# A change to a kernel

A Trainium2 kernel in Tile for eight cores. Each change is traced through the code before it is run; then its result is given, and at the end why.

## The inputs

From the reference program:

~~~python
D_MODEL = 1024
BATCH = 1
SEQ = 512
DEPTH = 1
HGRN_HEADS = 8
HGRN_DK = 128
HGRN_DV = 128
HGRN_WIDTH = HGRN_HEADS * HGRN_DK
HGRN_CHUNK = 64
CONV_CH = D_MODEL // 2
CONV_WIDTH = 31
N_EXPERTS = 16
N_GROUPS = 4
EXPERTS_PER_GROUP = N_EXPERTS // N_GROUPS
TOP_K = 2
EXPERT_FF = 512
IN_COLS = 4 * HGRN_WIDTH + 2 * CONV_CH + 2 * D_MODEL
EPS = 1e-6
kernel_name = "hgrn2_conformer_gated_moe_adaln"
_drawn_inputs = setup_float32
def setup_float32(seed: int = 0) -> dict:
    key = jax.random.key(0)
    ks = jax.random.split(key, 24)
    f32 = jnp.float32
    def nrm(k, shape, scale):
        return jax.random.normal(k, shape, f32) * scale
    H_DV = HGRN_HEADS * HGRN_DV
    return {
        "x": nrm(ks[0], (BATCH, SEQ, D_MODEL), 1.0),
        "c": nrm(ks[1], (BATCH, D_MODEL), 1.0),
        "w_ada": nrm(ks[2], (DEPTH, D_MODEL, 6 * D_MODEL), 0.5 * D_MODEL ** -0.5),
        "b_ada": nrm(ks[3], (DEPTH, 6 * D_MODEL), 0.02),
        "norm_mix_g": 1.0 + nrm(ks[4], (DEPTH, D_MODEL), 0.02),
        "w_in": nrm(ks[5], (DEPTH, D_MODEL, IN_COLS), D_MODEL ** -0.5),
        "hgrn_lb_logits": nrm(ks[6], (DEPTH, HGRN_WIDTH), 0.5),
        "hgrn_onorm_g": 1.0 + nrm(ks[7], (DEPTH, HGRN_HEADS, HGRN_DV), 0.02),
        "w_o_hgrn": nrm(ks[8], (DEPTH, H_DV, D_MODEL), H_DV ** -0.5),
        "conv_w": nrm(ks[9], (DEPTH, CONV_WIDTH, CONV_CH), CONV_WIDTH ** -0.5),
        "conv_b": nrm(ks[10], (DEPTH, CONV_CH), 0.02),
        "conv_ln_g": 1.0 + nrm(ks[11], (DEPTH, CONV_CH), 0.02),
        "conv_ln_b": nrm(ks[12], (DEPTH, CONV_CH), 0.02),
        "w_o_conv": nrm(ks[13], (DEPTH, CONV_CH, D_MODEL), CONV_CH ** -0.5),
        "w_out": nrm(ks[14], (DEPTH, D_MODEL, D_MODEL), D_MODEL ** -0.5),
        "norm_ffn_g": 1.0 + nrm(ks[15], (DEPTH, D_MODEL), 0.02),
        "w_router": nrm(ks[16], (D_MODEL, N_EXPERTS), D_MODEL ** -0.5),
        "router_bias": nrm(ks[17], (N_EXPERTS,), 0.01),
        "w_gate_e": nrm(ks[18], (DEPTH, N_EXPERTS, D_MODEL, EXPERT_FF), D_MODEL ** -0.5),
        "w_up_e": nrm(ks[19], (DEPTH, N_EXPERTS, D_MODEL, EXPERT_FF), D_MODEL ** -0.5),
        "w_down_e": nrm(ks[20], (DEPTH, N_EXPERTS, EXPERT_FF, D_MODEL), EXPERT_FF ** -0.5),
        "final_norm_g": 1.0 + nrm(ks[21], (D_MODEL,), 0.02),
    }
def setup_float32(seed=0):
    import zlib
    import numpy as np
    out = dict(_drawn_inputs(seed))
    spreads = {}
    factors = {'norm_mix_g': 4.899,
     'hgrn_onorm_g': 22.958,
     'conv_b': 34.136,
     'conv_ln_g': 51.424,
     'conv_ln_b': 64.0,
     'final_norm_g': 7.608,
     'norm_ffn_g': 8.0,
     'router_bias': 8.0}
    for name, (base, spread) in spreads.items():
        noise = np.random.default_rng([zlib.crc32(name.encode()), seed]).standard_normal(out[name].shape)
        drawn = base * np.exp(spread * noise) if base else spread * noise
        out[name] = __import__('jax').numpy.asarray(drawn.astype(out[name].dtype))
    for name, factor in factors.items():
        out[name] = (out[name] * factor).astype(out[name].dtype)
    return out
def setup_inputs():
    return {k: jnp.asarray(v).astype(jnp.bfloat16) for k, v in setup_float32(0).items()}
~~~

## The kernel

This version passes the check below.

~~~python
import numpy as np
from concourse import mybir
import concourse.bass as bass
BF = mybir.dt.bfloat16
F16 = mybir.dt.float16
F32 = mybir.dt.float32
FR = mybir.dt.float32r
AF = mybir.ActivationFunctionType
OP = mybir.AluOpType
AX = mybir.AxisListType
GROUPS = [list(range(8))]
EPS = 1e-6
def input_shard_spec():
    return {}
def _consts():
    u = np.arange(128)[:, None]
    t = np.arange(128)[None, :]
    mats = [(u == t)]
    for h in (2, 4, 8, 16, 32, 64):
        r = (t // (2 * h)) * 2 * h + h - 1
        mats.append(((t > r) & (u > r) & (u <= t)) | ((t <= r) & (u > t) & (u <= r)))
    mats.append(u <= t)
    mats.append(u > t)
    mats.append(np.ones((128, 128), bool))
    masks = [(u == t)]
    for h in (1, 2, 4, 8, 16, 32, 64):
        m = (u // (2 * h) == t // (2 * h)) & (u % (2 * h) < h) & (t % (2 * h) >= h)
        masks.append(m[:, (np.arange(128) % (2 * h)) >= h])
    id2 = (u % 64) == np.arange(64)[None, :]
    mats = np.concatenate(mats, 1)
    masks = np.concatenate(masks, 1)
    return mats.astype(np.float16), masks.astype(np.float16), id2.astype(np.float16)
def kernel(tc, ins, outs):
    ET = mybir.EngineType
    sb_cm = tc.sbuf_pool(name="sb", bufs=1)
    wk2_cm = tc.sbuf_pool(name="wk2", bufs=2)
    ps_cm = tc.psum_pool(name="ps", bufs=1)
    with sb_cm as sb, wk2_cm as wk2, ps_cm as ps:
        with tc.manual_schedule(engines={ET.PE, ET.Activation, ET.DVE, ET.SP, ET.Pool}):
            _body(tc, ins, outs, sb, wk2, ps)
def _body(tc, ins, outs, sb, wk2, ps):
    nc = tc.nc
    ET = mybir.EngineType
    V, A, G, PE, SP = nc.vector, nc.scalar, nc.gpsimd, nc.tensor, nc.sync
    out = outs[0]
    mats_np, masks_np, id2_np = _consts()
    mats_d = nc.inline_tensor(mats_np, name="c_mats")
    masks_d = nc.inline_tensor(masks_np, name="c_masks")
    id2_d = nc.inline_tensor(id2_np, name="c_id2")
    hg_cm = tc.sbuf_pool(name="hg", bufs=1)
    hg = hg_cm.__enter__()
    NB = {"F": 3, "D": 2, "S": 2, "O": 1}
    def bank(tag, dtype=F32, shape=(128, 512)):
        return ps.tile(list(shape), dtype, name="bank" + tag, tag="bank" + tag, bufs=NB[tag])
    bulk = []
    def ld(o, i, paced=True, depth=2):
        ins_ = SP.dma_start(out=o, in_=i)
        if paced:
            if len(bulk) >= depth:
                tc.add_manual_dep(ins_.ins, bulk[-depth].ins.name,
                                  mybir.DependencyInfo(mybir.DependencyClass.Sync, mybir.DependencyReason.DATA),
                                  reason="pace")
            bulk.append(ins_)
        return ins_
    win, w_ada, x = ins["w_in"], ins["w_ada"], ins["x"]
    xt = sb.tile([128, 4, 1024], BF, name="xt")
    for j in range(2):
        A.dma_start(out=xt[:, j], in_=x[0, j * 128 : (j + 1) * 128, :])
    crow = sb.tile([16, 128], BF, name="crow")
    SP.dma_start(out=crow[0:8, :], in_=ins["c"][0].rearrange("(k f) -> k f", f=128))
    SP.dma_start(out=crow[8:16, :], in_=ins["norm_mix_g"][0].rearrange("(k f) -> k f", f=128))
    pid = SP.partition_id()
    bada1 = sb.tile([1, 256], BF, name="bada1")
    SP.dma_start(out=bada1[:], in_=ins["b_ada"][0:1, bass.ds(pid * 256, 256)])
    wada1 = sb.tile([128, 8, 256], BF, name="wada1")
    SP.dma_start(out=wada1[:], in_=w_ada[0, :, bass.ds(pid * 256, 256)].rearrange("(k p) c -> p k c", p=128))
    W = sb.tile([128, 8, 7, 128], BF, name="W")
    def ldw(slot, col, n=128, off=0, **kw):
        ld(W[:, :, slot, off : off + n],
           win[0, :, bass.ds(pid * n + col, n)].rearrange("(k p) c -> p k c", p=128), **kw)
    for j in range(2, 4):
        SP.dma_start(out=xt[:, j], in_=x[0, j * 128 : (j + 1) * 128, :])
    rows = sb.tile([32, 128], BF, name="rows")
    rowon = sb.tile([1, 128], BF, name="rowon")
    rows2 = sb.tile([33, 128], BF, name="rows2")
    G.memset(rows2[:], 0.0)
    rows3 = sb.tile([16, 64], BF, name="rows3")
    mats = sb.tile([128, 10, 128], F16, name="mats")
    masks = hg.tile([128, 576], F16, name="masks")
    id2 = sb.tile([128, 64], F16, name="id2")
    ldw(0, 1024)
    ldw(1, 2048)
    for dup in range(2):
        SP.dma_start(out=rows2[0:31, dup * 64 : dup * 64 + 64], in_=ins["conv_w"][0, :, bass.ds(pid * 64, 64)])
    SP.dma_start(out=rows2[32:33, 0:64], in_=ins["conv_b"][0:1, bass.ds(pid * 64, 64)])
    SP.dma_start(out=rows2[32:33, 64:128], in_=ins["conv_b"][0:1, bass.ds(pid * 64, 64)])
    SP.dma_start(out=id2[:], in_=id2_d[:, :])
    ldw(2, 0)
    ld(mats[:], mats_d[:, :].rearrange("p (m t) -> p m t", t=128))
    ldw(6, 4096, 64)
    ldw(6, 4608, 64, 64)
    ld(masks[:], masks_d[:, :])
    ldw(3, 3072)
    SP.dma_start(out=rowon[:], in_=ins["hgrn_onorm_g"][0, bass.ds(pid, 1), :])
    SP.dma_start(out=rows3[0:8, :], in_=ins["conv_ln_g"][0].rearrange("(k f) -> k f", f=64))
    SP.dma_start(out=rows3[8:16, :], in_=ins["conv_ln_b"][0].rearrange("(k f) -> k f", f=64))
    ldw(4, 5120)
    ldw(5, 6144)
    bada2 = sb.tile([1, 512], BF, name="bada2")
    SP.dma_start(out=bada2[:], in_=ins["b_ada"][0:1, bass.ds(pid * 512 + 2048, 512)])
    SP.dma_start(out=rows[0:8, :], in_=ins["norm_ffn_g"][0].rearrange("(k f) -> k f", f=128))
    SP.dma_start(out=rows[8:16, :], in_=ins["final_norm_g"].rearrange("(k f) -> k f", f=128))
    wada2 = sb.tile([128, 8, 512], BF, name="wada2")
    for h in range(2):
        ld(wada2[:, h * 4 : h * 4 + 4], w_ada[0, h * 512 : h * 512 + 512, bass.ds(pid * 512 + 2048, 512)].rearrange("(k p) c -> p k c", p=128))
    A.preload_act_table_set("natural_log_exp_and_others")
    onesb = sb.tile([128, 128], BF, name="onesb")
    V.memset(onesb[:], 1.0)
    eps_t = sb.tile([128, 2], F32, name="eps_t")
    V.memset(eps_t[:, 0:1], EPS)
    V.memset(eps_t[:, 1:2], 512 * EPS)
    ones = sb.tile([128, 128], F16, name="ones")
    V.memset(ones[:], 1.0)
    identb_t = sb.tile([128, 128], BF, name="identb")
    G.affine_select(identb_t[:], onesb[:], pattern=[[-1, 128]], compare_op=OP.is_equal, fill=0.0, base=0, channel_multiplier=1)
    identb = identb_t[:]
    ident_t = sb.tile([128, 128], F16, name="ident")
    G.affine_select(ident_t[:], ones[:], pattern=[[-1, 128]], compare_op=OP.is_equal, fill=0.0, base=0, channel_multiplier=1)
    ident = ident_t[:]
    U = hg.tile([128, 272], F16, name="U")
    G.memset(U[:], 0.0)
    onem = sb.tile([64, 64], FR, name="onem")
    G.memset(onem[:].bitcast(F32), -1.0 / 512)
    pr = bank("F", BF, (128, 16))
    PE.transpose(pr[:], crow[:], identb[0:16, 0:16])
    ce = sb.tile([128, 8], F32, name="ce")
    A.activation(ce[:], pr[:, 0:8], AF.Exp, scale=-1.0)
    V.tensor_scalar_add(ce[:], ce[:], 1.0)
    V.reciprocal(ce[:], ce[:])
    cact = sb.tile([128, 8], F16, name="cact")
    V.tensor_tensor(cact[:], pr[:, 0:8], ce[:], OP.mult)
    gmix = sb.tile([128, 8], F32, name="gmix")
    V.tensor_copy(gmix[:], pr[:, 8:16])
    def matvec(wt, btile, n):
        p = bank("F", F32, (128, n))
        for j in range(n):
            for k in range(8):
                PE.matmul(p[:, j : j + 1], lhsT=wt[:, k, j * 128 : (j + 1) * 128], rhs=cact[:, k : k + 1],
                          start=(k == 0), stop=False)
            PE.matmul(p[:, j : j + 1], lhsT=btile[0:1, j * 128 : (j + 1) * 128], rhs=ones[0:1, 0:1],
                      start=False, stop=True)
        return p
    m1s = sb.tile([128, 2], F32, name="m1s")
    m1 = sb.tile([128, 8, 2], F32, name="m1")
    m2 = sb.tile([128, 8, 4], F32, name="m2")
    uo = sb.tile([64, 8, 2, 32], FR, name="uo")
    oo = sb.tile([128, 8, 64], F16, name="oo")
    gates = sb.tile([128, 2, 8, 64], F32, name="gates")
    class Block:
        def __init__(self, outs_, n):
            self.cm = tc.collective(replica_groups=GROUPS, shared_outs=outs_, sems=n)
            self.cc = self.cm.__enter__()
            self.n = 0
        def __call__(self, dst, src, **how):
            r = self.cc.sems[self.n]
            self.n += 1
            inc = self.cc.remote_dma_broadcast_einops(dst, src, remote_sem=r, **how)
            self.cc.wait_inc(r, inc, acquire=[dst])
        def close(self):
            self.cm.__exit__(None, None, None)
    xchg = Block([m1[:], uo[:], oo[:], gates[:], m2[:]], 7)
    ss = sb.tile([128, 4], F32, name="ss")
    lr = sb.tile([128, 4], F32, name="lr")
    rx = sb.tile([128, 4], F32, name="rx")
    rxh = sb.tile([128, 4], BF, name="rxh")
    rxl = sb.tile([128, 4], F32, name="rxl")
    dg = hg.tile([128, 4, 2, 128], BF, name="dg")
    hT = sb.tile([128, 8, 512], FR, name="hT")
    def stat(j):
        junk = hg.tile([128, 1024], BF, name="junk", tag="junk", bufs=2)
        if j % 2 == 0:
            A.activation(junk[:], xt[:, j], AF.Square, accum_out=ss[:, j : j + 1])
        else:
            V.scalar_tensor_tensor(junk[:], xt[:, j], 1.0, xt[:, j], OP.mult, OP.mult, accum_out=ss[:, j : j + 1])
    def rstd(jp):
        c2 = slice(2 * jp, 2 * jp + 2)
        A.activation(lr[:, c2], ss[:, c2], AF.Ln, scale=1.0 / 1024, bias=eps_t[:, 0:1])
        A.activation(rx[:, c2], lr[:, c2], AF.Exp, scale=-0.5)
        V.tensor_copy(rxh[:, c2], rx[:, c2])
        V.tensor_tensor(rxl[:, c2], rx[:, c2], rxh[:, c2], OP.subtract)
        for j in (2 * jp, 2 * jp + 1):
            V.tensor_scalar_mul(dg[:, j, 0, :], identb, rx[:, j : j + 1])
            V.tensor_scalar_mul(dg[:, j, 1, :], identb, rxl[:, j : j + 1])
    def xT(jp, tags):
        banks = [bank(t, F32, (128, 2, 2, 128)) for t in tags]
        for k in range(8):
            for jj in range(2):
                j = 2 * jp + jj
                for s_ in range(2):
                    PE.matmul(banks[k // 2][:, k % 2, jj, :], lhsT=xt[:, j, k * 128 : (k + 1) * 128], rhs=dg[:, j, s_, :],
                              start=(k % 2 == 0 and jj == 0 and s_ == 0), stop=(s_ == 1), skip_group_check=True)
        return banks
    stat(0)
    stat(1)
    rstd(0)
    p = matvec(wada1, bada1, 2)
    A.copy(m1s[:], p[:])
    xchg(m1[:], m1s[:], repeat="R p f -> S p R f")
    W32 = sb.tile([128, 8, 7, 128], FR, name="W32")
    for s_ in (0, 1, 2):
        G.tensor_copy(W32[:, :, s_, :], W[:, :, s_, :])
    b0 = xT(0, "DDSS")
    stat(2)
    stat(3)
    rstd(1)
    b1 = xT(1, "FFFO")
    m1f = m1[:].rearrange("p r j -> p (r j)")
    sh1 = m1f[:, 0:8]
    A1 = sb.tile([128, 8], F32, name="A1")
    V.scalar_tensor_tensor(A1[:], m1f[:, 8:16], 1.0, gmix[:], OP.add, OP.mult)
    for jp, bb in enumerate((b0, b1)):
        c = slice(jp * 256, jp * 256 + 256)
        for k in range(8):
            src = bb[k // 2][:, k % 2].rearrange("p a b -> p (a b)")
            if k % 2 == 0:
                V.tensor_scalar(hT[:, k, c], src, A1[:, k : k + 1], sh1[:, k : k + 1], OP.mult, OP.add)
            else:
                A.activation(hT[:, k, c], src, AF.Identity, scale=A1[:, k : k + 1], bias=sh1[:, k : k + 1])
    pfi = [bank("S") for _ in range(2)]
    def tok_proj(js):
        for k in range(8):
            for j in js:
                PE.matmul(pfi[j // 2][:, (j % 2) * 256 : (j % 2) * 256 + 256], lhsT=hT[:, k, j * 128 : (j + 1) * 128],
                          rhs=W32[:, k, 0:2, :], start=(k == 0 and j % 2 == 0), stop=(k == 7), skip_group_check=True)
    tok_proj((0, 1))
    tok_proj((2, 3))
    woc = []
    for half, tg_ in enumerate(("xt", "W")):
        w_ = sb.tile([64, 4, 1024], BF, name=f"woc{half}", tag=tg_)
        woc.append(w_)
    who = sb.tile([128, 8, 1024], BF, name="who")
    wout = sb.tile([128, 8, 1024], BF, name="wout")
    xo = sb.tile([64, 1024], BF, name="xo")
    ld(woc[0][:], ins["w_o_conv"][0, 0:256, :].rearrange("(r p) c -> p r c", p=64))
    for h in range(4):
        ld(who[:, 2 * h : 2 * h + 2], ins["w_o_hgrn"][0, h * 256 : h * 256 + 256, :].rearrange("(r p) c -> p r c", p=128))
    ld(xo[:], x[0, bass.ds(pid * 64, 64), :])
    ld(woc[1][:], ins["w_o_conv"][0, 256:512, :].rearrange("(r p) c -> p r c", p=64))
    wrb = sb.tile([128, 8, 16], BF, name="wrb")
    ld(wrb[:], ins["w_router"].rearrange("(k p) e -> p k e", p=128), paced=False)
    rb = sb.tile([64, 16], BF, name="rb")
    ld(rb[:], ins["router_bias"][:].partition_broadcast(64), paced=False)
    for h in range(4):
        ld(wout[:, 2 * h : 2 * h + 2], ins["w_out"][0, h * 256 : h * 256 + 256, :].rearrange("(r p) c -> p r c", p=128))
    esel_np = np.zeros((8, 16, 2), np.float16)
    for r in range(8):
        esel_np[r, r, 0] = 1
        esel_np[r, r + 8, 1] = 1
    esel_d = nc.inline_tensor(esel_np, name="c_esel")
    iota_d = nc.inline_tensor(np.arange(1, 513, dtype=np.float16), name="c_iota")
    icol_d = nc.inline_tensor((np.arange(128)[:, None] + 128 * np.arange(4)[None, :] + 1).astype(np.float32), name="c_icol")
    tri_np = np.tile(np.tril(np.ones((4, 4)), -1).reshape(1, 16), (64, 1)).astype(np.float32)
    tri_d = nc.inline_tensor(tri_np, name="c_tri")
    esel = sb.tile([16, 2], F16, name="esel")
    iota = sb.tile([128, 512], F16, name="iota")
    icol = sb.tile([128, 4], F32, name="icol")
    ld(iota[:], iota_d[:].partition_broadcast(128), paced=False)
    ld(icol[:], icol_d[:, :], paced=False)
    tri = sb.tile([64, 16], F32, name="tri")
    ld(esel[:], esel_d[bass.ds(pid, 1), :, :].rearrange("o e j -> (o e) j"), paced=False)
    ld(tri[:], tri_d[:, :], paced=False)
    sp = hg.tile([128, 4, 128], F16, name="sp")
    vv = hg.tile([128, 4, 128], F16, name="vv")
    def fi(jj, w):
        return pfi[jj][:].rearrange("p (j w c) -> p j w c", j=2, w=2)[:, :, w, :]
    def logf_part(jj):
        cl = hg.tile([128, 2, 128], F32, name="t1", tag="t1", bufs=2)
        V.tensor_scalar(cl[:], fi(jj, 0), -85.0, None, OP.max)
        A.activation(cl[:], cl[:], AF.Exp, scale=-1.0)
        A.activation(sp[:, jj * 2 : jj * 2 + 2, :], cl[:], AF.Ln, bias=1.0)
    def vv_part(jj):
        t2 = hg.tile([128, 2, 128], F32, name="t2", tag="t2", bufs=2)
        A.activation(t2[:], fi(jj, 1), AF.Tanh, scale=0.5)
        V.scalar_tensor_tensor(vv[:, jj * 2 : jj * 2 + 2, :], t2[:], 1.0, fi(jj, 1), OP.add, OP.mult)
    def proj_mm(p, slot, ks):
        for k in ks:
            PE.matmul(p[:], lhsT=W32[:, k, slot, :], rhs=hT[:, k, :], start=(k == 0), stop=(k == 7))
    qT = hg.tile([128, 512], FR, name="qT")
    kT = hg.tile([128, 512], FR, name="kT")
    po = bank("O")
    def decay(terms):
        p = bank("D")
        for j in range(4):
            for n, (src, m) in enumerate(terms[j]):
                PE.matmul(p[:, j * 128 : (j + 1) * 128], lhsT=sp[:, src, :],
                          rhs=(ident if m == 0 else mats[:, m, :]),
                          start=(n == 0), stop=(n == len(terms[j]) - 1))
        return p
    terms = {0: [[(j, 0)] for j in range(4)]}
    for li in range(1, 7):
        terms[li] = [[(j, li)] for j in range(4)]
    terms[7] = [[(0, 8)], [(1, 7)], [(2, 8)], [(3, 7)]]
    terms[8] = [[(0, 8), (1, 9)], [(1, 8)], [(2, 7)], [(3, 7), (2, 9)]]
    nmm = [0]
    total = 4 + 4 + 6 * 4 + 2 + 2
    def omm(s, tcols, P_):
        PE.matmul(tcols, lhsT=vv[:, s, :], rhs=P_, start=(nmm[0] == 0), stop=(nmm[0] == total - 1),
                  skip_group_check=True)
        nmm[0] += 1
    dps, Xs, Ps, Es, sps = {}, {}, {}, {}, {}
    def D(l):
        dps[l] = decay(terms[l])
    def E(l):
        Es[l] = hg.tile([128, 512], F32, name="E", tag="E", bufs=3)
        A.activation(Es[l][:], dps[l][:], AF.Exp, scale=-1.0)
    def halves(t, h):
        v = t[:].rearrange("p (b two h) -> p b two h", two=2, h=h)
        return v[:, :, 0, :], v[:, :, 1, :]
    def X(l, first=None):
        Xt = hg.tile([128, 512], F16, name="X", tag="X", bufs=3)
        Xs[l] = Xt
        h = 1 << l
        x0_, x1_ = halves(Xt, h)
        e0_, e1_ = halves(Es[l], h)
        (first or G).tensor_tensor(x0_, halves(kT, h)[0], e0_, OP.mult)
        V.tensor_tensor(x1_, halves(qT, h)[1], e1_, OP.mult)
    def second(ap, l, j):
        h = 1 << l
        return ap[:, j * 128 : (j + 1) * 128].rearrange("p (b two h) -> p b two h", two=2, h=h)[:, :, 1, :]
    def S(l):
        p = bank("S")
        sps[l] = p
        for j in range(4):
            c = slice(j * 128, (j + 1) * 128)
            if l == "d":
                PE.matmul(p[:, c], lhsT=kT[:, c], rhs=qT[:, c], start=True, stop=True)
            elif l <= 6:
                PE.matmul(p[:, j * 64 : j * 64 + 64], lhsT=(kT if l == 0 else Xs[l])[:, c], rhs=second(Xs[l], l, j),
                          start=True, stop=True)
        if l == 7:
            for b in range(2):
                PE.matmul(p[:, b * 128 : (b + 1) * 128], lhsT=Xs[l][:, b * 256 : b * 256 + 128],
                          rhs=Xs[l][:, b * 256 + 128 : b * 256 + 256], start=True, stop=True)
        if l == 8:
            for s_ in range(2):
                PE.matmul(p[:, s_ * 256 : (s_ + 1) * 256], lhsT=Xs[l][:, s_ * 128 : (s_ + 1) * 128],
                          rhs=Xs[l][:, 256:512], start=True, stop=True)
    def P(l):
        p = sps[l]
        if l == "d":
            t = hg.tile([128, 4, 128], F16, name="Pd", tag="Pd", bufs=1)
            V.tensor_tensor(t[:], p[:].rearrange("p (j t) -> p j t", j=4),
                            masks[:, 0:128].unsqueeze(1).to_broadcast([128, 4, 128]), OP.mult)
        elif l <= 6:
            t = hg.tile([128, 4, 64], F16, name="P", tag="P", bufs=2)
            V.tensor_tensor(t[:], p[:, 0:256].rearrange("p (j t) -> p j t", j=4),
                            masks[:, 128 + l * 64 : 192 + l * 64].unsqueeze(1).to_broadcast([128, 4, 64]), OP.mult)
        elif l == 7:
            t = hg.tile([128, 2, 128], F16, name="P7", tag="P", bufs=2)
            V.tensor_copy(t[:], p[:, 0:256].rearrange("p (j t) -> p j t", j=2))
        else:
            t = hg.tile([128, 2, 256], F16, name="P8", tag="Pd", bufs=1)
            V.tensor_copy(t[:], p[:].rearrange("p (j t) -> p j t", j=2))
        Ps[l] = t
    def O(l):
        t = Ps[l]
        if l == "d":
            for j in range(4):
                omm(j, po[:, j * 128 : (j + 1) * 128], t[:, j, :])
        elif l <= 6:
            for j in range(4):
                omm(j, second(po, l, j), t[:, j, :])
        elif l == 7:
            for b in range(2):
                omm(2 * b, po[:, b * 256 + 128 : b * 256 + 256], t[:, b, :])
        else:
            for s_ in range(2):
                omm(s_, po[:, 256:512], t[:, s_, :])
    pq = bank("F")
    proj_mm(pq, 2, range(8))
    pr2 = bank("F", BF, (128, 34))
    PE.transpose(pr2[:, 0:33], rows2[:], identb[0:33, 0:33])
    logf_part(0)
    logf_part(1)
    wT = sb.tile([128, 34], F32, name="wT")
    V.tensor_copy(wT[:], pr2[:])
    cdiag = hg.tile([128, 16, 2, 64], F16, name="cdiag")
    G.memset(cdiag[0:64, 0:1, 1, :], 0.0)
    cd = [(0, 0, 0, 16, 0), (1, 1, 0, 16, 0), (1, 0, 0, 16, 1), (0, 1, 1, 16, 1)]
    def cdiag_part(i, eng):
        q, p_, d0, d1, w0 = cd[i]
        q_ = slice(q * 64, q * 64 + 64)
        n = d1 - d0
        eng.tensor_tensor(cdiag[q_, d0:d1, p_, :], id2[q_].unsqueeze(1).to_broadcast([64, n, 64]),
                          wT[q_, w0 : w0 + 2 * n : 2].unsqueeze(2).to_broadcast([64, n, 64]), OP.mult)
    D(0)
    E(0)
    V.tensor_copy(qT[:], pq[:])
    V.tensor_copy(W32[:, :, 6, :], W[:, :, 6, :])
    pcab = bank("F")
    proj_mm(pcab, 6, range(4))
    D(1)
    E(1)
    V.tensor_scalar(kT[:], Es[0][:], -1.0, 1.0, OP.mult, OP.add)
    A.preload_act_table_set("exp_and_others")
    vv_part(0)
    vv_part(1)
    X0 = hg.tile([128, 512], FR, name="X0")
    Xs[0] = X0
    V.tensor_tensor(halves(X0, 1)[1], halves(qT, 1)[1], halves(Es[0], 1)[1], OP.mult)
    cdiag_part(0, G)
    cdiag_part(1, G)
    G.tensor_copy(W32[:, :, 3, :], W[:, :, 3, :])
    proj_mm(pcab, 6, range(4, 8))
    X(1, V)
    D(2)
    S("d")
    S(0)
    tb = hg.tile([64, 512], F32, name="tb")
    A.activation(tb[:], pcab[64:128, :], AF.Tanh, scale=0.5)
    E(2)
    P("d")
    cdiag_part(2, V)
    cdiag_part(3, V)
    D(3)
    P(0)
    X(2, V)
    tbv = tb[:].rearrange("p (s two) -> p s two", two=2)
    cav = pcab[0:64, :].rearrange("p (s two) -> p s two", two=2)
    V.scalar_tensor_tensor(U[0:64, 15:271], tbv[:, :, 0], 1.0, cav[:, :, 0], OP.add, OP.mult)
    V.scalar_tensor_tensor(U[64:128, 15:271], tbv[:, :, 1], 1.0, cav[:, :, 1], OP.add, OP.mult)
    E(3)
    O("d")
    S(1)
    pog = bank("F")
    proj_mm(pog, 3, range(4))
    X(3)
    P(1)
    O(0)
    D(4)
    E(4)
    G.tensor_copy(W32[:, :, 4, :], W[:, :, 4, :])
    S(2)
    proj_mm(pog, 3, range(4, 8))
    X(4, V)
    P(2)
    O(1)
    D(5)
    E(5)
    sog = hg.tile([128, 512], F32, name="sog")
    A.activation(sog[:], pog[:], AF.Tanh, scale=0.5)
    S(3)
    pc = bank("F", F32, (128, 256))
    def conv_mm(rng):
        for i in rng:
            PE.matmul(pc[:], lhsT=cdiag[:, i].rearrange("p a b -> p (a b)"), rhs=U[:, i : i + 256],
                      start=(i == 0), stop=(i == 15))
    conv_mm(range(0, 8))
    X(5)
    P(3)
    O(2)
    D(6)
    E(6)
    G.tensor_copy(W32[:, :, 5, :], W[:, :, 5, :])
    S(4)
    conv_mm(range(8, 16))
    X(6, V)
    P(4)
    O(3)
    D(7)
    E(7)
    us = hg.tile([128, 256], FR, name="us")
    V.tensor_scalar(us[:], pc[:], 0.5, wT[:, 32:33], OP.mult, OP.add)
    for p_ in range(2):
        xchg(uo[:, :, p_, :], us[p_ * 64 : p_ * 64 + 64, :].rearrange("p (s t) -> p s t", s=8),
             rearrange="R p S t -> S p R t")
    S(5)
    X(7, V)
    P(5)
    O(4)
    D(8)
    E(8)
    A.preload_act_table_set("natural_log_exp_and_others")
    S(6)
    X(8, V)
    P(6)
    O(5)
    pga = bank("F")
    proj_mm(pga, 4, range(0, 4))
    S(7)
    P(7)
    S(8)
    P(8)
    O(6)
    V.scalar_tensor_tensor(sog[:], sog[:], 1.0, pog[:], OP.add, OP.mult)
    pr = bank("F", BF, (128, 34))
    PE.transpose(pr[:, 0:16], rows[0:16, :], identb[0:16, 0:16])
    PE.transpose(pr[:, 32:33], rowon[:], identb[0:1, 0:1])
    PE.transpose(pr[0:64, 16:32], rows3[:], identb[0:16, 0:16])
    cols = sb.tile([128, 34], F32, name="cols")
    O(7)
    V.tensor_copy(cols[:, 0:16], pr[:, 0:16])
    V.tensor_scalar_mul(cols[:, 32:33], pr[:, 32:33], 0.5)
    V.tensor_copy(cols[0:64, 16:32], pr[0:64, 16:32])
    gffn, gfin, gon, lng, lnb = cols[:, 0:8], cols[:, 8:16], cols[:, 32:33], cols[0:64, 16:24], cols[0:64, 24:32]
    sq = sb.tile([128, 512], BF, name="sq")
    rn = hg.tile([128, 512], F32, name="rn", tag="X0")
    og = sb.tile([128, 512], F16, name="og")
    pss = bank("S")
    TH = [slice(0, 256), slice(256, 512)]
    def o_sq(h):
        A.activation(sq[:, h], po[:, h], AF.Square)
        V.tensor_tensor(sog[:, h], sog[:, h], po[:, h], OP.mult)
    def o_fin(h):
        PE.matmul(pss[:, h], lhsT=onesb[:], rhs=sq[:, h], start=True, stop=True)
        A.activation(rn[:, h], pss[:, h], AF.Ln, scale=1.0 / 128, bias=eps_t[:, 1:2])
        A.activation(rn[:, h], rn[:, h], AF.Exp, scale=-0.5)
        V.scalar_tensor_tensor(og[:, h], sog[:, h], gon, rn[:, h], OP.mult, OP.mult)
    o_sq(TH[0])
    O(8)
    assert nmm[0] == total
    pm = bank("D", F32, (64, 64))
    for r in range(8):
        PE.matmul(pm[:], lhsT=onem[:], rhs=uo[:, r].rearrange("p a b -> p (a b)"), start=(r == 0), stop=(r == 7))
    uof = uo[:].rearrange("p r a b -> p r (a b)")
    uc = sb.tile([64, 8, 64], F32, name="uc")
    o_sq(TH[1])
    o_fin(TH[0])
    o_fin(TH[1])
    xchg(oo[:], og[:].rearrange("p (s t) -> p s t", s=8), rearrange="R p S t -> S p R t")
    hg_cm.__exit__(None, None, None)
    V.tensor_tensor(uc[:], uof, pm[:].unsqueeze(1).to_broadcast([64, 8, 64]), OP.add)
    usq = sb.tile([64, 8, 64], BF, name="usq")
    A.activation(usq[:], uc[:], AF.Square)
    proj_mm(pga, 4, range(4, 8))
    pm2 = bank("D", F32, (64, 64))
    for r in range(8):
        PE.matmul(pm2[:], lhsT=onesb[0:64, 0:64], rhs=usq[:, r, :], start=(r == 0), stop=(r == 7))
    ru = sb.tile([64, 64], F32, name="ru")
    A.activation(ru[:], pm2[:], AF.Ln, scale=1.0 / 512, bias=eps_t[0:64, 0:1])
    A.activation(ru[:], ru[:], AF.Exp, scale=-0.5)
    A.preload_act_table_set("exp_and_others")
    pgb = bank("F")
    proj_mm(pgb, 5, range(8))
    gsend = sb.tile([128, 2, 512], F32, name="gsend")
    def gate(g, p):
        A.activation(gsend[:, g], p[:], AF.Tanh, scale=0.5)
        V.tensor_scalar(gsend[:, g], gsend[:, g], 0.5 / (1 + g), 0.5 / (1 + g), OP.mult, OP.add)
        xchg(gates[:, g], gsend[:, g].rearrange("p (s t) -> p s t", s=8), rearrange="R p S t -> S p R t")
    V.tensor_tensor(uc[:], uc[:], ru[:].unsqueeze(1).to_broadcast([64, 8, 64]), OP.mult)
    V.tensor_tensor(uc[:], uc[:], lng.unsqueeze(2).to_broadcast([64, 8, 64]), OP.mult)
    V.tensor_tensor(uc[:], uc[:], lnb.unsqueeze(2).to_broadcast([64, 8, 64]), OP.add)
    gate(0, pga)
    ut = sb.tile([64, 8, 64], F32, name="ut")
    A.activation(ut[:], uc[:], AF.Tanh, scale=0.5)
    gate(1, pgb)
    A.preload_act_table_set("natural_log_exp_and_others")
    uf = sb.tile([64, 8, 64], F16, name="uf")
    for p_ in range(2):
        c = slice(p_ * 32, p_ * 32 + 32)
        V.scalar_tensor_tensor(uf[:, :, p_::2], ut[:, :, c], 1.0, uc[:, :, c], OP.add, OP.mult)
    p = matvec(wada2, bada2, 4)
    m2s = sb.tile([128, 4], F32, name="m2s")
    A.copy(m2s[:], p[:])
    xchg(m2[:], m2s[:], repeat="R p f -> S p R f")
    xchg.close()
    h2T = [sb.tile([128, 4, 8, 64], BF, name=f"h2T{i}", tag=("gsend" if i == 0 else "wada1")) for i in range(2)]
    combT = sb.tile([16, 8, 64], F16, name="combT")
    xch2 = Block([h2T[0][:], h2T[1][:], combT[:]], 3)
    m2f = m2[:].rearrange("p r j -> p (r j)")
    g1, sh2, g2 = m2f[:, 0:8], m2f[:, 8:16], m2f[:, 24:32]
    def bc(v, n=8):
        return v.unsqueeze(2).to_broadcast([128, n, 64])
    def bt(v, n=8):
        return v.unsqueeze(1).to_broadcast([128, n, 64])
    H = [slice(0, 4), slice(4, 8)]
    pxo = bank("S", BF, (128, 8, 64))
    for d in range(8):
        PE.transpose(pxo[:, d, :], xo[:, d * 128 : (d + 1) * 128], identb[0:64, 0:64])
    xoT = sb.tile([128, 8, 64], BF, name="xoT")
    A.copy(xoT[:], pxo[:])
    pya = bank("F", F32, (128, 8, 64))
    pyb = bank("F", F32, (128, 8, 64))
    ma = sb.tile([128, 8, 64], F32, name="ma")
    mb = sb.tile([128, 8, 64], F32, name="mb")
    mg = sb.tile([128, 8, 64], F16, name="mg")
    for d in range(8):
        for r in range(8):
            PE.matmul(pyb[:, d, :], lhsT=woc[r // 4][:, r % 4, d * 128 : (d + 1) * 128], rhs=uf[:, r, :],
                      start=(r == 0), stop=(r == 7))
    for d in range(8):
        for r in range(8):
            PE.matmul(pya[:, d, :], lhsT=who[:, r, d * 128 : (d + 1) * 128], rhs=oo[:, r, :],
                      start=(r == 0), stop=(r == 7))
    V.tensor_tensor(mb[:], gates[:, 1], pyb[:], OP.mult)
    for h in H:
        V.tensor_tensor(ma[:, h], gates[:, 0, h], pya[:, h], OP.mult)
        V.tensor_tensor(mg[:, h], ma[:, h], mb[:, h], OP.add)
    A2 = sb.tile([128, 8], F32, name="A2")
    V.scalar_tensor_tensor(A2[:], m2f[:, 16:24], 1.0, gffn, OP.add, OP.mult)
    wr = sb.tile([128, 8, 16], FR, name="wr")
    G.tensor_copy(wr[:], wrb[:])
    pmo = bank("F", F32, (128, 8, 64))
    for kh in range(2):
        for d in range(8):
            for r in range(kh * 4, kh * 4 + 4):
                PE.matmul(pmo[:, d, :], lhsT=wout[:, r, d * 128 : (d + 1) * 128], rhs=mg[:, r, :],
                          start=(kh == 0 and d == 0 and r == 0), stop=(r == 7), skip_group_check=True)
    x2 = sb.tile([128, 8, 64], F32, name="x2")
    sqx = sb.tile([128, 8, 64], BF, name="sqx", tag="sq")
    for h in H:
        V.tensor_tensor(x2[:, h], pmo[:, h], bc(g1[:, h], 4), OP.mult)
        V.tensor_tensor(x2[:, h], x2[:, h], xoT[:, h], OP.add)
        A.activation(sqx[:, h], x2[:, h], AF.Square)
    def rms_finish(s_, pq_):
        for k in range(8):
            PE.matmul(pq_[:], lhsT=onesb[:], rhs=s_[:, k, :], start=(k == 0), stop=(k == 7))
        rr_ = wk2.tile([128, 64], F32, name="rr", tag="rr")
        A.activation(rr_[:], pq_[:], AF.Ln, scale=1.0 / 1024, bias=eps_t[:, 0:1])
        A.activation(rr_[:], rr_[:], AF.Exp, scale=-0.5)
        return rr_
    xa = sb.tile([128, 8, 64], F32, name="xa", tag="ma")
    V.tensor_tensor(xa[:], x2[:], bc(A2[:]), OP.mult)
    rr = rms_finish(sqx, bank("D", F32, (128, 64)))
    wg = sb.tile([128, 2, 8, 512], BF, name="wg", tag="W32")
    wu = sb.tile([128, 2, 8, 512], BF, name="wu", tag="hT")
    wd = sb.tile([128, 2, 4, 1024], BF, name="wd", tag="who")
    def expert(w_, e):
        return ins[w_][0, bass.ds(pid + 8 * e, 1)]
    for e in range(2):
        for w_, n_ in ((wg, "w_gate_e"), (wu, "w_up_e")):
            for h in range(2):
                ld(w_[:, e, h * 4 : h * 4 + 4],
                   expert(n_, e)[:, h * 512 : h * 512 + 512, :].rearrange("o (k p) f -> p (o k) f", p=128))
    for e in range(2):
        for h in range(2):
            ld(wd[:, e, h * 2 : h * 2 + 2],
               expert("w_down_e", e)[:, h * 256 : h * 256 + 256, :].rearrange("o (k p) f -> p (o k) f", p=128))
    h2r = sb.tile([128, 8, 64], FR, name="h2r")
    h2 = sb.tile([128, 8, 64], BF, name="h2")
    for i, h in enumerate(H):
        V.tensor_tensor(xa[:, h], xa[:, h], bt(rr[:], 4), OP.mult)
        V.tensor_tensor(h2r[:, h], xa[:, h], bc(sh2[:, h], 4), OP.add)
        A.copy(h2[:, h], h2r[:, h])
        xch2(h2T[i][:], h2[:, h], repeat="R p k t -> S p k R t")
    plg = bank("D", F32, (64, 16))
    for k in range(8):
        PE.matmul(plg[:], lhsT=h2r[:, k, :], rhs=wr[:, k, :], start=(k == 0), stop=(k == 7))
    sc = sb.tile([64, 16], F32, name="sc")
    A.activation(sc[:], plg[:], AF.Exp, scale=-1.0)
    V.tensor_scalar_add(sc[:], sc[:], 1.0)
    V.reciprocal(sc[:], sc[:])
    sel = sb.tile([64, 16], F32, name="sel")
    V.tensor_tensor(sel[:], sc[:], rb[:], OP.add)
    def rank(v, ng):
        aj = v.unsqueeze(2).to_broadcast([64, ng, 4, 4])
        ai = v.unsqueeze(3).to_broadcast([64, ng, 4, 4])
        gt = sb.tile([64, ng, 4, 4], F32, name=f"gt{ng}")
        eq = sb.tile([64, ng, 4, 4], F32, name=f"eq{ng}")
        V.tensor_tensor(gt[:], aj, ai, OP.is_gt)
        V.tensor_tensor(eq[:], aj, ai, OP.is_equal)
        V.tensor_tensor(eq[:].rearrange("p g i j -> p g (i j)"), eq[:].rearrange("p g i j -> p g (i j)"),
                        tri[:].unsqueeze(1).to_broadcast([64, ng, 16]), OP.mult)
        V.tensor_tensor(gt[:], gt[:], eq[:], OP.add)
        cnt = sb.tile([64, ng, 4], F32, name=f"cnt{ng}")
        V.tensor_reduce(cnt[:], gt[:], axis=AX.X, op=OP.add)
        return cnt
    sel3 = sel[:].rearrange("p (g i) -> p g i", g=4)
    cnt = rank(sel3, 4)
    m = sb.tile([64, 4, 4], F32, name="m")
    V.tensor_scalar(m[:], cnt[:], 1.5, None, OP.is_lt)
    sm = sb.tile([64, 4, 4], F32, name="sm")
    V.tensor_tensor(sm[:], sel3, m[:], OP.mult)
    gs = sb.tile([64, 1, 4], F32, name="gs")
    V.tensor_reduce(gs[:, 0, :], sm[:], axis=AX.X, op=OP.add)
    cnt2 = rank(gs[:], 1)
    gm = sb.tile([64, 4], F32, name="gm")
    V.tensor_scalar(gm[:], cnt2[:, 0, :], 0.5, None, OP.is_lt)
    V.tensor_tensor(m[:], m[:], gm[:].unsqueeze(2).to_broadcast([64, 4, 4]), OP.mult)
    V.tensor_tensor(m[:], m[:], sc[:].rearrange("p (g i) -> p g i", g=4), OP.mult)
    wsum = sb.tile([64, 1], F32, name="wsum")
    V.tensor_reduce(wsum[:], m[:].rearrange("p g i -> p (g i)"), axis=AX.X, op=OP.add)
    V.reciprocal(wsum[:], wsum[:])
    comb = sb.tile([64, 16], F16, name="comb")
    V.tensor_scalar_mul(comb[:], m[:].rearrange("p g i -> p (g i)"), wsum[:, 0:1])
    pct = bank("D", F16, (16, 64))
    PE.transpose(pct[:], comb[:], ident[0:64, 0:64])
    cts = sb.tile([16, 64], F16, name="cts")
    V.tensor_copy(cts[:], pct[:])
    xch2(combT[:], cts[:], repeat="R e t -> S e R t")
    xch2.close()
    mo_cm = tc.sbuf_pool(name="mo", bufs=1)
    mo = mo_cm.__enter__()
    cyc = ["F", "D", "F", "S", "F", "D", "S"]
    ci = [0]
    def nxt(dt=F32, shape=(128, 512)):
        ci[0] += 1
        return bank(cyc[(ci[0] - 1) % 7], dt, shape)
    h2tok = sb.tile([128, 4, 1024], BF, name="h2tok", tag="wada2")
    for i in range(2):
        for c in range(4):
            pt = nxt(BF, (128, 512))
            for k in range(4):
                PE.transpose(pt[:, k * 128 : (k + 1) * 128], h2T[i][:, k, 2 * c : 2 * c + 2, :].rearrange("p r t -> p (r t)"), identb)
            A.copy(h2tok[:, c, i * 512 : i * 512 + 512], pt[:])
    A.preload_act_table_set("silu_and_others")
    x2h = sb.tile([128, 8, 64], F16, name="x2h")
    G.tensor_copy(x2h[:], x2[:])
    sgs = [[mo.tile([128, 2, 512], BF, name=f"sg{e}{i}") for i in range(2)] for e in range(2)]
    for e in range(2):
        for t_ in sgs[e]:
            G.memset(t_[:], 0.0)
    ys = mo.tile([128, 2, 4, 1024], BF, name="ys")
    G.memset(ys[:, :, 1:4, :], 0.0)
    ctf = combT[:].rearrange("e r t -> e (r t)")
    pcc = bank("O", F32, (128, 4, 10))
    for c in range(4):
        PE.matmul(pcc[:, c, 0:2], lhsT=ctf[:, c * 128 : (c + 1) * 128], rhs=esel[:], start=(c == 0), stop=True,
                  skip_group_check=True)
    mk = sb.tile([128, 4, 2], F16, name="mk")
    V.tensor_scalar(mk[:], pcc[:, :, 0:2], 0.0, None, OP.is_gt)
    cmb = sb.tile([128, 4, 2], F16, name="cmb")
    V.tensor_copy(cmb[:], pcc[:, :, 0:2])
    prk = bank("D", F32, (128, 5, 2))
    for c in range(5):
        for c2 in range(min(c + 1, 4)):
            PE.matmul(prk[:, c, :], lhsT=(mats[:, 7, :] if c2 == c else ones[:]), rhs=mk[:, c2, :],
                      start=(c == 0), stop=(c2 == min(c, 3)), skip_group_check=True)
    slf = sb.tile([128, 4, 2], F32, name="slf")
    V.tensor_tensor(slf[:], prk[:, 0:4, :], mk[:], OP.mult)
    slh = sb.tile([128, 4, 2], F16, name="slh")
    cnt32 = sb.tile([1, 8], mybir.dt.int32, name="cnt32")
    fl = sb.tile([1, 2, 3], F32, name="fl")
    V.tensor_scalar(cnt32[0:1, 0:2], prk[0:1, 4, :], 1.0, None, OP.max)
    V.tensor_tensor(fl[:], prk[0:1, 4, :].unsqueeze(2).to_broadcast([1, 2, 3]),
                    iota[0:1, 127:511:128].unsqueeze(1).to_broadcast([1, 2, 3]), OP.is_gt)
    V.tensor_scalar(cnt32[0:1, 2:8], fl[:].rearrange("p a b -> p (a b)"), 511.0, 1.0, OP.mult, OP.add)
    V.tensor_copy(slh[:], slf[:])
    Pt = [sb.tile([128, 4, 512], BF, name=f"Pg{e}", tag=("xt" if e else "W")) for e in range(2)]
    for e in range(2):
        for c in range(4):
            V.tensor_scalar(Pt[e][:, c, :], iota[:], slf[:, c, e : e + 1], None, OP.is_equal)
    def dyn(eng, et):
        _, vals = nc.values_load_multi_w_load_instructions(
            cnt32[0:1, :], engines=[et], min_val=1, max_val=512,
            skip_runtime_bounds_check_because="counts of 512 tokens, clamped to 1..512 when they are made")
        regs = [eng.shape_register(n) for n in range(8)]
        for q in range(2):
            eng.move_shape(regs[q * 4 : q * 4 + 4], [[(1, v)] for v in vals[q * 4 : q * 4 + 4]])
        return regs[0:2], regs[2:8]
    pn, pfl = dyn(PE, ET.PE)
    an, afl = dyn(A, ET.Activation)
    vn, vfl = dyn(V, ET.DVE)
    hs_t = sb.tile([128, 2, 8, 512], BF, name="hs", tag="wout")
    hs = [hs_t[:, e] for e in range(2)]
    for k in range(8):
        for e in range(2):
            p = nxt()
            for c in range(4):
                PE.matmul(p[:].shape_from_register(pn[e]), lhsT=h2tok[:, c, k * 128 : (k + 1) * 128],
                          rhs=Pt[e][:, c, :].shape_from_register(pn[e]), start=(c == 0), stop=(c == 3))
            if e == 0:
                A.activation(hs[e][:, k, :].shape_from_register(an[0]), p[:].shape_from_register(an[0]), AF.Copy)
            else:
                V.tensor_copy(hs[e][:, k, :].shape_from_register(vn[e]), p[:].shape_from_register(vn[e]))
    pcs = bank("O", F32, (128, 8))
    for e in range(2):
        for c in range(4):
            for t_ in range(4):
                PE.matmul(pcs[:, e * 4 + c : e * 4 + c + 1], lhsT=Pt[e][:, t_, c * 128 : (c + 1) * 128], rhs=cmb[:, t_, e : e + 1],
                          start=(e == 0 and c == 0 and t_ == 0), stop=(t_ == 3), skip_group_check=True)
    yRt = sb.tile([128, 2, 8, 4, 64], BF, name="yRt", tag="xt")
    yR = [yRt[:, i] for i in range(2)]
    oall = [sb.tile([64, 8, 512], BF, name=f"oall{i}", tag=("wada2" if i == 0 else "W")) for i in range(2)]
    xch3 = Block([yR[0], yR[1], oall[0][:], oall[1][:]], 4)
    cs = sb.tile([128, 8], F32, name="cs")
    V.tensor_copy(cs[:], pcs[:])
    PT = mo.tile([128, 2, 4, 512], BF, name="PT")
    for e in range(2):
        pr_ = nxt()
        for c in range(4):
            PE.matmul(pr_[:, c * 128 : (c + 1) * 128], lhsT=slh[:, c, e : e + 1].to_broadcast([128, 128]), rhs=ident,
                      start=(c == 0), stop=True, skip_group_check=True)
        slr = mo.tile([128, 512], F16, name=f"slr{e}")
        A.copy(slr[:], pr_[:])
        for c in range(4):
            V.tensor_scalar(PT[:, e, c, :], slr[:], icol[:, c : c + 1], None, OP.is_equal)
    a_ = [mo.tile([128, 4, 512], BF, name=f"a{e}") for e in range(2)]
    for e in range(2):
        for f in range(4):
            pg, pu = nxt(), nxt()
            for w_, p in ((wg, pg), (wu, pu)):
                for k in range(8):
                    PE.matmul(p[:].shape_from_register(pn[e]), lhsT=w_[:, e, k, f * 128 : (f + 1) * 128],
                              rhs=hs[e][:, k, :].shape_from_register(pn[e]), start=(k == 0), stop=(k == 7))
            sg = sgs[e][f % 2]
            A.activation(sg[:, 0, :].shape_from_register(an[e]), pg[:].shape_from_register(an[e]), AF.Silu)
            V.tensor_copy(sg[:, 1, :].shape_from_register(vn[e]), pu[:].shape_from_register(vn[e]))
            V.tensor_tensor(a_[e][:, f, :], sg[:, 0, :], sg[:, 1, :], OP.mult)
    A.preload_act_table_set("natural_log_exp_and_others")
    def fit(ap, regs, e, c):
        return ap if c == 0 else ap.shape_from_register(regs[e * 3 + c - 1])
    order = [(0, 0), (1, 0)] + [(e, c) for c in range(1, 4) for e in range(2)]
    for e, c in order:
        for h in range(2):
            p = nxt()
            for f in range(4):
                PE.matmul(fit(p[:], pfl, e, c), lhsT=a_[e][:, f, c * 128 : (c + 1) * 128],
                          rhs=fit(wd[:, e, f, h * 512 : h * 512 + 512], pfl, e, c), start=(f == 0), stop=(f == 3))
            o_ = ys[:, e, c, h * 512 : h * 512 + 512]
            if h == 0:
                A.activation(fit(o_, afl, e, c), fit(p[:], afl, e, c), AF.Copy, scale=cs[:, e * 4 + c : e * 4 + c + 1])
            else:
                V.tensor_scalar(fit(o_, vfl, e, c), fit(p[:], vfl, e, c), cs[:, e * 4 + c : e * 4 + c + 1], None, OP.mult)
    yT = [sb.tile([128, 4, 512], BF, name=f"yT{i}", tag=("gsend" if i == 0 else "wada1")) for i in range(2)]
    px3 = bank("O")
    for i in range(2):
        for d in range(4 * i, 4 * i + 4):
            p = nxt()
            for n, (e, c) in enumerate(order):
                PE.matmul(fit(p[:], pfl, e, c), lhsT=ys[:, e, c, d * 128 : (d + 1) * 128],
                          rhs=fit(PT[:, e, c, :], pfl, e, c), start=(n == 0), stop=(n == 7))
            if d % 2 == 0:
                V.tensor_scalar_mul(yT[i][:, d % 4, :], p[:], g2[:, d : d + 1])
            else:
                A.mul(yT[i][:, d % 4, :], p[:], g2[:, d : d + 1])
        xch3(yR[i], yT[i][:].rearrange("p k (s t) -> p k s t", s=8), rearrange="R p k S t -> S p R k t")
    sq3 = sb.tile([128, 8, 64], BF, name="sq3")
    x3 = sb.tile([128, 8, 64], F32, name="x3", tag="uc")
    px3v = px3[:].rearrange("p (k t) -> p k t", k=8)
    for i, h in enumerate(H):
        cs = slice(i * 256, i * 256 + 256)
        PE.matmul(px3[:, cs], lhsT=ident, rhs=x2h[:, h].rearrange("p k t -> p (k t)"), start=(i == 0), stop=False,
                  skip_group_check=True)
        for r in range(8):
            PE.matmul(px3[:, cs], lhsT=ident, rhs=yR[i][:, r].rearrange("p k t -> p (k t)"), start=False,
                      stop=(r == 7), skip_group_check=True)
        A.activation(sq3[:, h], px3v[:, h], AF.Square)
        V.tensor_tensor(x3[:, h], px3v[:, h], bc(gfin[:, h], 4), OP.mult)
    rr = rms_finish(sq3, bank("D", F32, (128, 64)))
    ofin = sb.tile([128, 8, 64], BF, name="ofin")
    pot = bank("F", BF, (64, 8, 128))
    orow = [sb.tile([64, 512], BF, name=f"orow{i}") for i in range(2)]
    for i, h in enumerate(H):
        V.tensor_tensor(ofin[:, h], x3[:, h], bt(rr[:], 4), OP.mult)
        for d in range(4 * i, 4 * i + 4):
            PE.transpose(pot[:, d, :], ofin[:, d, :], identb)
        A.copy(orow[i][:], pot[:, h].rearrange("p k c -> p (k c)"))
        xch3(oall[i][:], orow[i][:], repeat="R p f -> S p R f")
        SP.dma_start(out=out[0, :, i * 512 : i * 512 + 512].rearrange("(r p) f -> p r f", r=8), in_=oall[i][:])
    xch3.close()
    mo_cm.__exit__(None, None, None)
~~~

## The check

Each version is built for the chip and then run in the instruction-level simulator with its race detector on. The run must end, and the outputs must be finite and agree with the reference within bounds. A version can fail by a data race, a semaphore race, a deadlock, NaN or inf, wrong values, a read of memory that it has not written, or a refusal by the build. The simulator fills memory that was never written with NaN and refuses most reads of bytes that still belong to an earlier tile. Tile gives a tile its slot at its first write; tiles of one tag take their slots in the order in which the code first writes them, while other ready work may be reordered; a deadlock over slots is found when the kernel is built.

## Change 1, to the kernel above

~~~diff
--- before.py
+++ after.py
@@ -566,7 +566,17 @@
     xchg.close()
     h2T = [sb.tile([128, 4, 8, 64], BF, name=f"h2T{i}", tag=("gsend" if i == 0 else "wada1")) for i in range(2)]
     combT = sb.tile([16, 8, 64], F16, name="combT")
+    wr = sb.tile([128, 8, 16], FR, name="wr")
+    G.tensor_copy(wr[:], wrb[:])
     xch2 = Block([h2T[0][:], h2T[1][:], combT[:]], 3)
+    mo_cm = tc.sbuf_pool(name="mo", bufs=1)
+    mo = mo_cm.__enter__()
+    sgs = [[mo.tile([128, 2, 512], BF, name=f"sg{e}{i}") for i in range(2)] for e in range(2)]
+    for e in range(2):
+        for t_ in sgs[e]:
+            G.memset(t_[:], 0.0)
+    ys = mo.tile([128, 2, 4, 1024], BF, name="ys")
+    G.memset(ys[:, :, 1:4, :], 0.0)
     m2f = m2[:].rearrange("p r j -> p (r j)")
     g1, sh2, g2 = m2f[:, 0:8], m2f[:, 8:16], m2f[:, 24:32]
     def bc(v, n=8):
@@ -598,8 +608,6 @@
         V.tensor_tensor(mg[:, h], ma[:, h], mb[:, h], OP.add)
     A2 = sb.tile([128, 8], F32, name="A2")
     V.scalar_tensor_tensor(A2[:], m2f[:, 16:24], 1.0, gffn, OP.add, OP.mult)
-    wr = sb.tile([128, 8, 16], FR, name="wr")
-    G.tensor_copy(wr[:], wrb[:])
     pmo = bank("F", F32, (128, 8, 64))
     for kh in range(2):
         for d in range(8):
@@ -689,8 +697,6 @@
     V.tensor_copy(cts[:], pct[:])
     xch2(combT[:], cts[:], repeat="R e t -> S e R t")
     xch2.close()
-    mo_cm = tc.sbuf_pool(name="mo", bufs=1)
-    mo = mo_cm.__enter__()
     cyc = ["F", "D", "F", "S", "F", "D", "S"]
     ci = [0]
     def nxt(dt=F32, shape=(128, 512)):
@@ -706,12 +712,6 @@
     A.preload_act_table_set("silu_and_others")
     x2h = sb.tile([128, 8, 64], F16, name="x2h")
     G.tensor_copy(x2h[:], x2[:])
-    sgs = [[mo.tile([128, 2, 512], BF, name=f"sg{e}{i}") for i in range(2)] for e in range(2)]
-    for e in range(2):
-        for t_ in sgs[e]:
-            G.memset(t_[:], 0.0)
-    ys = mo.tile([128, 2, 4, 1024], BF, name="ys")
-    G.memset(ys[:, :, 1:4, :], 0.0)
     ctf = combT[:].rearrange("e r t -> e (r t)")
     pcc = bank("O", F32, (128, 4, 10))
     for c in range(4):
@@ -729,6 +729,9 @@
     slf = sb.tile([128, 4, 2], F32, name="slf")
     V.tensor_tensor(slf[:], prk[:, 0:4, :], mk[:], OP.mult)
     slh = sb.tile([128, 4, 2], F16, name="slh")
+    pwarm = nxt()
+    for _ in range(7):
+        PE.matmul(pwarm[:], lhsT=ident, rhs=iota[:], start=True, stop=True)
     cnt32 = sb.tile([1, 8], mybir.dt.int32, name="cnt32")
     fl = sb.tile([1, 2, 3], F32, name="fl")
     V.tensor_scalar(cnt32[0:1, 0:2], prk[0:1, 4, :], 1.0, None, OP.max)
@@ -739,7 +742,7 @@
     Pt = [sb.tile([128, 4, 512], BF, name=f"Pg{e}", tag=("xt" if e else "W")) for e in range(2)]
     for e in range(2):
         for c in range(4):
-            V.tensor_scalar(Pt[e][:, c, :], iota[:], slf[:, c, e : e + 1], None, OP.is_equal)
+            (G if e else V).tensor_scalar(Pt[e][:, c, :], iota[:], slf[:, c, e : e + 1], None, OP.is_equal)
     def dyn(eng, et):
         _, vals = nc.values_load_multi_w_load_instructions(
             cnt32[0:1, :], engines=[et], min_val=1, max_val=512,
@@ -753,13 +756,13 @@
     vn, vfl = dyn(V, ET.DVE)
     hs_t = sb.tile([128, 2, 8, 512], BF, name="hs", tag="wout")
     hs = [hs_t[:, e] for e in range(2)]
-    for k in range(8):
-        for e in range(2):
+    for e in range(2):
+        for k in range(8):
             p = nxt()
             for c in range(4):
                 PE.matmul(p[:].shape_from_register(pn[e]), lhsT=h2tok[:, c, k * 128 : (k + 1) * 128],
                           rhs=Pt[e][:, c, :].shape_from_register(pn[e]), start=(c == 0), stop=(c == 3))
-            if e == 0:
+            if k % 2:
                 A.activation(hs[e][:, k, :].shape_from_register(an[0]), p[:].shape_from_register(an[0]), AF.Copy)
             else:
                 V.tensor_copy(hs[e][:, k, :].shape_from_register(vn[e]), p[:].shape_from_register(vn[e]))
@@ -784,7 +787,7 @@
         slr = mo.tile([128, 512], F16, name=f"slr{e}")
         A.copy(slr[:], pr_[:])
         for c in range(4):
-            V.tensor_scalar(PT[:, e, c, :], slr[:], icol[:, c : c + 1], None, OP.is_equal)
+            G.tensor_scalar(PT[:, e, c, :], slr[:], icol[:, c : c + 1], None, OP.is_equal)
     a_ = [mo.tile([128, 4, 512], BF, name=f"a{e}") for e in range(2)]
     for e in range(2):
         for f in range(4):
@@ -797,7 +800,6 @@
             A.activation(sg[:, 0, :].shape_from_register(an[e]), pg[:].shape_from_register(an[e]), AF.Silu)
             V.tensor_copy(sg[:, 1, :].shape_from_register(vn[e]), pu[:].shape_from_register(vn[e]))
             V.tensor_tensor(a_[e][:, f, :], sg[:, 0, :], sg[:, 1, :], OP.mult)
-    A.preload_act_table_set("natural_log_exp_and_others")
     def fit(ap, regs, e, c):
         return ap if c == 0 else ap.shape_from_register(regs[e * 3 + c - 1])
     order = [(0, 0), (1, 0)] + [(e, c) for c in range(1, 4) for e in range(2)]
@@ -812,6 +814,7 @@
                 A.activation(fit(o_, afl, e, c), fit(p[:], afl, e, c), AF.Copy, scale=cs[:, e * 4 + c : e * 4 + c + 1])
             else:
                 V.tensor_scalar(fit(o_, vfl, e, c), fit(p[:], vfl, e, c), cs[:, e * 4 + c : e * 4 + c + 1], None, OP.mult)
+    A.preload_act_table_set("natural_log_exp_and_others")
     yT = [sb.tile([128, 4, 512], BF, name=f"yT{i}", tag=("gsend" if i == 0 else "wada1")) for i in range(2)]
     px3 = bank("O")
     for i in range(2):
~~~

### Trace

1. The hunks, in order.
 - `wr` and its `G.tensor_copy` move ahead of `xch2`.
 - Pool `mo` opens right after `xch2`. The four `sgs` tiles and `ys` are allocated and zeroed there instead of after `xch2.close()`.
 - The old copies of those lines are removed in three places.
 - `pwarm = nxt()` takes one PSUM bank and seven matmuls of `ident` by `iota` write it.
 - `Pt[1]` (tag "xt") is written by `G` instead of `V`.
 - The gather loop becomes e outer, k inner. The evacuating engine is chosen by `k % 2` instead of by `e`.
 - `PT` is written by `G` instead of `V`.
 - The preload of "natural_log_exp_and_others" moves from before the down projection to after it.

2. The early `wr`. Could `G` wait for a load that itself waits for `G`? `wrb` is loaded by SP behind `woc[1]`, which takes tag "W". Its slot is free once the copies `W32[:, :, s_, :] <- W` are done. The last of these on `G` is slot 5, issued beside `E(6)`, long before. The SP loads ahead of `wrb` therefore need nothing later on `G`. The reader, the `plg` matmuls, still follows the write. This closes.

3. The early `mo`. Its bytes can coincide with those of `hg`, which left at `hg_cm.__exit__`. Readers of `hg` tiles include the remote sends from `us`; the last computing ones are in `o_fin`. All are printed before the new memsets, so the memsets depend only on earlier code. `sb`, `wk2` and `mo` hold the same tiles as before and `hg` is gone in both versions, so the peak does not grow. Zeroing stays ahead of the first partial writes: `sg[:, 0, :]` by Activation and `ys[:, e, c, ...]` for c of 1 to 3. `ys` at c = 0 is written in full by `fit(..., c == 0)`. This closes.

4. `pwarm`. The `h2tok` loop calls `nxt()` eight times, so `pwarm` is the ninth: index 8 % 7 = 1, tag "D". "D" has two slots. The preceding D tiles are the `pt` of call 6 and then `prk`. Does `pwarm` overwrite `prk`, which `cnt32` and `fl` read afterwards? It takes the slot of the older `pt`, whose only reader is an `A.copy` printed earlier. The next D tile is call 13, in the gather, and it takes `prk`'s slot after `cnt32` and `fl` have read it; those lines are printed earlier and need only `prk` and `iota`. The shapes are 128 by 128 and 128 by 512, one 2 KiB bank of fp32, with every operand F16. Each matmul has `start=True`, and the Trainium skill's TensorE page says MATMULs start and complete in program order. Nothing reads the result. This closes.

5. The shifted rotation. From here each `nxt()` tag is one step further round "F D F S F D S". `pg, pu` are consecutive calls; F has 3 slots, D 2, S 2, and the neighbouring tags always differ, the wrap S to F included. Each tile's reader is printed before the same slot is asked for again. No cycle over slots arises.

6. `Pt[1]` on `G`. The operands are `iota` (SBUF), `slf` as a [128,1] scalar (SBUF) and an SBUF output, so the rule that GpSimd cannot touch PSUM is not met. `slf` is written by `V` from `prk` beforehand. The former "xt" tile, `woc[0]`, was last read by the `pyb` matmuls. The readers of `Pt[1]` are the gather and `pcs`, and `yRt` later takes the same tag behind them. `PT` on `G` reads `slr` and `icol`, both SBUF, and `slr` is written by `A.copy` from `pr_`. Comparison of integers up to 512 with equality is exact in F16 and F32. These places close on their operands.

7. The gather, traced by hand. The matmul writes `p[:].shape_from_register(pn[e])`, that is n_e columns, where n_e is `cnt32[0, e]`, the clamped token count of expert pid + 8e.
 - e = 0, k = 0: `V` copies `vn[0]` = n_0 columns. Matches.
 - e = 0, k = 1: `A.activation(hs[e][:, k, :].shape_from_register(an[0]), p[:].shape_from_register(an[0]), AF.Copy)` copies n_0 columns. Matches.
 - e = 1, k = 0: `V` uses `vn[1]` = n_1. Matches.
 - e = 1, k = 1: the branch `if k % 2` now goes to Activation, which still names `an[0]`. It copies n_0 columns of a `p` that holds n_1 columns. The last trip, e = 1, k = 7, is the same, so four of the eight k slices of `hs[1]` are affected.

8. Does n_0 equal n_1, so that the constant index does no harm? `mk` is made per core from `esel` for experts pid and pid + 8, and the `prk` matmuls sum each column separately into `prk[0, 4, :]`. Nothing equates the two counts. They come from routing of 512 tokens, two experts each, over 16 experts: 64 on average but data-dependent, and equality would be needed on all eight cores.

9. Case n_1 > n_0, with 70 against 60 as an example. `hs[1][:, 1, 60:70]` has no write. Is there another writer or a zero fill? `hs_t` is tagged "wout" and has no memset, so those bytes still belong to the earlier `wout` tile. The reader is the FFN matmul, `rhs=hs[e][:, k, :].shape_from_register(pn[e])`, which takes 70 columns. The read touches bytes that this tile never wrote.

10. Case n_1 < n_0, with 60 against 70. Activation reads `p` columns 60 to 69. The gather matmuls wrote only 60 columns of this `p`, so the rest of the bank is an earlier tile's data. The Trainium skill's PSUM page says a `first_mm` matmul clears bits over the bank but leaves unwritten bytes with their old data. The read is again of bytes this tile did not write. Both directions of inequality therefore reach the same kind of failure.

11. The table preload. Between Silu and the moved preload, Activation runs only `Copy` with a scale; the ScalarE page lists copy among the functions present in every set. The later `Square`, `Ln` and `Exp` follow the moved preload. This closes.

12. Weighing. The moved pool, the warm-up bank and the `G` operands close on printed lines. The gather's `an[0]` for expert e = 1 does not: any core with unequal counts reads either unwritten `hs[1]` columns or unwritten PSUM columns. This depends on routing, not on a schedule, and equality on all eight cores is very unlikely. The invalid read comes before any output comparison. The forecast is a refused read of memory holding another tile's data.

Verdict before the run: it reads memory that it has not written, or goes out of bounds (chance of passing: 4 in 100).

### Result

The version read memory that it had not written, or went out of bounds.

~~~text
concourse.bass_interp.WorkerFailure: Worker process crashed during simulation: 1 (exit code 1), 2 (exit code 1), 3 (exit code 1), 4 (exit code 1), 5 (exit code 1), 6 (exit code 1), 7 (exit code 1), 8 (exit code 1)
Worker 1 raised RuntimeError: Attempt to read data for psum tensor bankF_1381 (id: 72) accessed memory that's potentially conflicting with
- bankF_1339 (line 54, id: 65)
(The other workers' errors are in this exception's `raised`, and on stderr.)
~~~

## Trying a fix

Steps 7 and 10 found this. `bankF_1381` fits call 19 (e = 1, k = 1), the only F bank `an[0]` misreads; `bankF_1339`, seven tiles earlier by id (72 against 65), fits call 12, its slot's previous owner. The copy must use `an[e]`; `an[0]` occurs in no other printed line.

~~~diff
--- before.py
+++ after.py
@@ -764,5 +764,5 @@
                           rhs=Pt[e][:, c, :].shape_from_register(pn[e]), start=(c == 0), stop=(c == 3))
             if k % 2:
-                A.activation(hs[e][:, k, :].shape_from_register(an[0]), p[:].shape_from_register(an[0]), AF.Copy)
+                A.activation(hs[e][:, k, :].shape_from_register(an[e]), p[:].shape_from_register(an[e]), AF.Copy)
             else:
                 V.tensor_copy(hs[e][:, k, :].shape_from_register(vn[e]), p[:].shape_from_register(vn[e]))
~~~

With `an[e]`, Activation reads and writes exactly the n_e columns that the gather matmuls wrote and that the expert matmuls read, for odd k as `V` does for even k. `an[1]` already exists and serves the Silu. No tile or bank is added. The remaining risk is a fault hidden behind the crash, in the `G` comparisons for `PT`, the shifted rotation or the moved preload; their operands and order looked sound, so a pass is expected. Chance of passing: 91 in 100.

The patched version passed the check.

The pass bears out that the invalid read is gone once Activation takes `an[e]`; the patched version was not run on a chip. The patch cures the fault, adds no order and gives up no part of the change. No other printed place needs mending. The early `mo`, `pwarm`, the comparisons on `G` and the moved preload passed together with it, and no run tested one of them alone.

## Why change 1 failed

Rule, from the check: the simulator refuses most reads of bytes that still belong to an earlier tile, a copy's out of PSUM among them, so such a copy may take only columns that were written through this tile, here by its matmuls. Before the change, the gather's Activation copy ran only under `if e == 0`, where `an[0]` was the right count.

On a chip worker 1's surplus columns would go into `hs[1]` beyond n_1, which the FFN matmuls do not read: harmless. On a core with n_1 > n_0, columns n_0 to n_1 - 1 of the odd k slices would keep old bytes that the FFN reads, giving wrong values; which cores those are is not printed.

The trace in hindsight. Step 7 decided it, by following `an[0]` into e = 1; step 10 gave the direction that worker 1's PSUM message shows. Recounted, and they hold: `pwarm` is the 9th call and takes D, `prk`'s slot goes to call 13, four odd k slices are affected, 512 * 2 / 16 = 64. Step 8 could not fix the counts from printed lines and said so; the result settles that n_0 exceeds n_1 on worker 1. Step 9's case, n_1 > n_0, is not shown by the printed error, since the other workers' errors are not printed. The places that the trace closed (`mo`, `wr`, `pwarm`, the `G` operands, the preload) stand unchanged in the patched version, which passed.

To carry over. When a loop over experts is reordered and its engine choice moves from the expert index to another index, check that each shape register in both branches is still indexed by the expert whose columns the matmul wrote.
